# A change to a kernel

A Trainium2 kernel in Tile. Each change is traced through the code before it is run; then its result is given, and at the end why.

## The inputs

From the reference program:

~~~python
D_MODEL = 1024
BATCH = 1
SEQ = 512
DEPTH = 2
CHUNK = 64
Q_BLOCK = 128
PLE_DIM = 256
MIX_WIDTH = D_MODEL // 2
POOL_WINDOWS = (2, 4, 8, 16)
POOL_GROUPS = len(POOL_WINDOWS)
POOL_GROUP_DIM = MIX_WIDTH // POOL_GROUPS
CONV_WIDTH = 3
ATTN_HEADS = 4
ATTN_HEAD_DIM = MIX_WIDTH // (2 * ATTN_HEADS)
ATTN_V_DIM = 2 * ATTN_HEAD_DIM
ATTN_QK_WIDTH = ATTN_HEADS * 2 * ATTN_HEAD_DIM
ATTN_V_WIDTH = ATTN_HEADS * ATTN_V_DIM
N_BRANCHES = 3
D_IN = 4 * MIX_WIDTH + 2 * ATTN_QK_WIDTH + ATTN_V_WIDTH + N_BRANCHES * D_MODEL
D_FF = 4 * D_MODEL
EPS = 1e-6
NEG_INF = -1e30
DEPTH_2 = 1
ROPE_THETA = 500000.0
NEG = -1e30
MLA_HEADS = 8
MLA_NOPE = 64
MLA_ROPE = 32
MLA_QK = MLA_NOPE + MLA_ROPE
MLA_V = 64
MLA_Q_LORA = 768
MLA_KV_LORA = 256
NSA_HEADS = 8
NSA_KV_GROUPS = 2
NSA_REP = NSA_HEADS // NSA_KV_GROUPS
NSA_HEAD = 64
NSA_ROT = NSA_HEAD // 4
CMP_LEN = 32
CMP_STRIDE = 16
CMP_HIDDEN = 256
SEL_LEN = 64
SEL_TOP = 8
SEL_Q_BLOCK = 64
WINDOW = 256
N_NSA_BRANCH = 3
N_BRANCH = 2
def setup_inputs(seed=0):
    out = dict(first_inputs(seed))
    for name, value in second_inputs(seed + 1).items():
        if name != "x":
            out[name + "_2"] = value
    return out
def setup_inputs(seed=0):
    import zlib
    import numpy as np
    out = dict(_drawn_inputs(seed))
    spreads = {}
    factors = {'lam_q1': 6.374,
     'lam_q2': 4.282,
     'norm_ple_g': 3.674,
     'ada_b_2': 7.103,
     'norm1_gain_2': 8.0,
     'mla_q_a_gain_2': 8.0,
     'mla_w_q_b_2': 7.754,
     'mla_kv_a_gain_2': 22.473,
     'mla_q_gain_2': 8.0,
     'mla_k_gain_2': 8.0,
     'nsa_q_gain_2': 8.0,
     'nsa_kc_gain_2': 8.0,
     'nsa_ks_gain_2': 35.486,
     'nsa_kw_gain_2': 30.709,
     'cmp_pos_k_2': 8.0,
     'cmp_w1_k_2': 8.0,
     'cmp_w2_k_2': 8.0,
     'cmp_pos_v_2': 8.0,
     'cmp_w1_v_2': 4.433,
     'cmp_w2_v_2': 3.607,
     'norm2_gain_2': 8.0}
    for name, (base, spread) in spreads.items():
        noise = np.random.default_rng([zlib.crc32(name.encode()), seed]).standard_normal(out[name].shape)
        drawn = base * np.exp(spread * noise) if base else spread * noise
        out[name] = __import__('jax').numpy.asarray(drawn.astype(out[name].dtype))
    for name, factor in factors.items():
        out[name] = (out[name] * factor).astype(out[name].dtype)
    return out
~~~

## The kernel

This version passes the check below. Parts that the changes do not touch are left out, as marked.

~~~python
import math
from contextlib import ExitStack
import concourse.bass as bass
import concourse.tile as tile
from concourse import mybir
from concourse._compat import with_exitstack
F32 = mybir.dt.float32
F32R = mybir.dt.float32r
I32 = mybir.dt.int32
AF = mybir.ActivationFunctionType
ALU = mybir.AluOpType
AX = mybir.AxisListType
PSUM = bass.MemoryType.PSUM
EPS = 1e-6
NEG = -1e30
T = 512
NT = 4
KD = 8
UC = 1024
C1 = [("g_mix", 8), ("g_mlp", 8), ("g_ple", 8), ("pool_s", 4), ("conv", 12), ("qg", 1), ("kg", 1), ("sub", 1)]
C2 = [("n1", 8), ("n2", 8), ("qa", 6), ("kva", 2), ("mq", 1), ("mk", 1), ("nq", 1), ("ks", 1), ("kw", 1), ("ada_b", 48)]
ROWS = [("mq_r", 32), ("mk_r", 32), ("ga", 96), ("gb", 96), ("kc_r", 64), ("pos_k", 32), ("pos_v", 32)]
CONST = [("ident", 128), ("causal", 128), ("window", 128), ("chunk", 128), ("cmpm", 128), ("rowok", 1), ("cnt", 16), ("sel", 256), ("inv", 24)]
def _offsets(spec, base=0):
    out = {}
    for n, w in spec:
        out[n] = (base, w)
        base += w
    return out, base
@with_exitstack
def model_kernel(ctx: ExitStack, tc: tile.TileContext, d: dict, out: bass.AP):
    nc = tc.nc
    pe, act, dve, pool, sp = nc.tensor, nc.scalar, nc.vector, nc.gpsimd, nc.sync
    cp = ctx.enter_context(tc.tile_pool(name="cp", bufs=1))
    qp = ctx.enter_context(tc.tile_pool(name="qp", bufs=2))
    wp = ctx.enter_context(tc.tile_pool(name="wp", bufs=2))
    tp = ctx.enter_context(tc.tile_pool(name="tp", bufs=2))
    sm = ctx.enter_context(tc.tile_pool(name="sm", bufs=4))
    dram = ctx.enter_context(tc.tile_pool(name="dram", bufs=1, space=bass.MemoryType.DRAM))
    ps = ctx.enter_context(tc.tile_pool(name="ps", bufs=2, space=PSUM))
    QB = {"u": 4, "qk": 4, "v": 2, "yc": 2, "yab": 2, "m": 2}
    def quad(tag, dt=F32R, name=None):
        return qp.tile([128, 4, T], dt, tag=tag, bufs=QB[tag], name=name or f"q_{tag}")
    def tmp(w=528, name="tmp"):
        return tp.tile([128, 528], F32, tag="tmp", bufs=5, name=name)
    def small(w, name="s"):
        return sm.tile([128, w], F32, tag=f"s{w}", bufs=6, name=f"{name}{w}")
    def acc(name="acc"):
        return ps.tile([128, T], F32, tag="acc", bufs=3, name=name)
    def psT(name="T"):
        return ps.tile([128, T], F32, tag="T", bufs=2, name=name)
    def psS(name="S"):
        return ps.tile([128, T], F32, tag="S", bufs=2, name=name)
    def psP(name="P"):
        return ps.tile([128, T], F32, tag="P", bufs=1, name=name)
    def f(ap):
        return ap.bitcast(F32)
    co, ncst = _offsets(CONST)
    cst = cp.tile([128, ncst], F32, name="cst")
    sp.dma_start(cst, d["cst"])
    def C(n):
        return cst[:, co[n][0] : co[n][0] + co[n][1]]
    c1o, n1 = _offsets(C1)
    c2o, n2 = _offsets(C2)
    cols = cp.tile([128, 2 * n1 + n2], F32, name="cols")
    sp.dma_start(cols, d["cols"])
    def col(layer, n, j=0, w=1):
        if layer < 2:
            b = layer * n1 + c1o[n][0] + j
        else:
            b = 2 * n1 + c2o[n][0] + j
        return cols[:, b : b + w]
    ro, nrow = _offsets(ROWS)
    rows = cp.tile([128, nrow], F32, name="rows")
    sp.dma_start(rows, d["rows"])
    def row(n):
        return rows[:, ro[n][0] : ro[n][0] + ro[n][1]]
    ident = C("ident")
    mk = cp.tile([128, 4, 128], F32R, name="mk")
    act.activation(mk, cst[:, 0:512].rearrange("p (a b) -> p a b", a=4), AF.Copy)
    identR, causalR, windowR, chunkR = (mk[:, i, :] for i in range(4))
    h = []
    def load_h(src):
        q = [quad("m", F32, name=f"h{j}") for j in range(2)]
        h[:] = [q[k // 4][:, k % 4, :] for k in range(KD)]
        for k in range(KD):
            sp.dma_start(h[k], src[k])
    load_h(d["xT"])
    home = [d["xT"]] + [dram.tile([KD, 128, T], F32, name=f"hd{j}") for j in range(2)]
    class W:
        def __init__(self, src, ncols):
            self.p = []
            for a in range(0, ncols, UC):
                w = min(UC, ncols - a)
                raw = wp.tile([128, UC], F32, tag="raw", bufs=3, name="raw")
                sp.dma_start(raw[:, :w], src[:, a : a + w])
                hi = wp.tile([128, UC], F32R, tag="whi", bufs=2, name="whi")
                lo = wp.tile([128, UC], F32R, tag="wlo", bufs=2, name="wlo")
                act.activation(hi[:, :w], raw[:, :w], AF.Copy)
                dve.tensor_sub(lo[:, :w], raw[:, :w], f(hi)[:, :w])
                self.p.append((hi, lo))
        def hi(self, a, w):
            return self.p[a // UC][0][:, a % UC : a % UC + w]
        def lo(self, a, w):
            return self.p[a // UC][1][:, a % UC : a % UC + w]
    def fm(out_ps, w, base, kts, hs, ls, start=True, stop=True):
        n = len(kts)
        for j, k in enumerate(kts):
            a = w.hi(base + j * 128, 128)
            pe.matmul(out_ps, a, hs(k), start=start and j == 0, stop=False)
            pe.matmul(out_ps, a, ls(k), start=False, stop=False)
        for j, k in enumerate(kts):
            pe.matmul(out_ps, w.lo(base + j * 128, 128), hs(k), start=False, stop=stop and j == n - 1)
    def tm(units, per, width, nk, hs, ls):
        o = [acc(), acc(), acc(), psP()]
        k = 0
        for src in units:
            w = W(src, per * width)
            for a in range(per):
                for t in range(NT):
                    s = slice(t * 128, t * 128 + 128)
                    pe.matmul(o[t][:, :width], hs(k)[:, s], w.hi(a * width, width), start=k == 0, stop=False)
                    pe.matmul(o[t][:, :width], hs(k)[:, s], w.lo(a * width, width), start=False, stop=False)
                    pe.matmul(o[t][:, :width], ls(k)[:, s], w.hi(a * width, width), start=False, stop=k == nk - 1)
                k += 1
        return o
    def split(hi, lo, src, scale=None):
        if scale is None:
            act.activation(hi, src, AF.Copy)
            dve.tensor_sub(lo, src, f(hi))
        else:
            act.activation(hi, src, AF.Copy, scale=scale)
            dve.scalar_tensor_tensor(out=lo, in0=src, scalar=scale, in1=f(hi), op0=ALU.mult, op1=ALU.subtract)
    def rsqrt(ss, w, inv_n, p=128):
        a = small(w, "ra")[:p]
        dve.tensor_scalar(a, ss, inv_n, EPS, op0=ALU.mult, op1=ALU.add)
        y = small(w, "ry")[:p]
        u = small(w, "ru")[:p]
        dve.tensor_scalar(u.bitcast(I32), a.bitcast(I32), 1, None, op0=ALU.logical_shift_right)
        dve.tensor_scalar(y.bitcast(I32), u.bitcast(I32), -1.0, float(0x5F3759DF), op0=ALU.mult, op1=ALU.add)
        for _ in range(3):
            dve.scalar_tensor_tensor(out=u, in0=y, scalar=-0.5, in1=y, op0=ALU.mult, op1=ALU.mult)
            dve.tensor_mul(u, u, a)
            dve.scalar_tensor_tensor(out=y, in0=u, scalar=1.5, in1=y, op0=ALU.add, op1=ALU.mult)
        return y
    def sumsq_step(box, src, first):
        if first:
            box.append(tp.tile([128, T], F32, tag="ss", bufs=1, name="ss"))
            act.activation(box[0], src, AF.Square)
        else:
            q = tmp()[:, :T]
            act.activation(q, src, AF.Square)
            dve.tensor_add(box[0], box[0], q)
    def tok_cols(box, inv_n, p_rows=128):
        t = psT()
        for j in range(NT):
            pe.transpose(t[:, j * 128 : j * 128 + 128], box[0][:, j * 128 : j * 128 + 128], ident)
        ss = small(4)
        dve.tensor_reduce(ss, t.rearrange("p (a b) -> p a b", a=NT), axis=AX.X, op=ALU.add)
        return rsqrt(ss, 4, inv_n)
    def tok_bcast(rc):
        t = psT()
        for j in range(NT):
            pe.transpose(t[:, j * 128 : j * 128 + 128], rc[:, j : j + 1].to_broadcast([128, 128]), ident)
        R = tp.tile([128, T], F32, tag="R", bufs=1, name="R")
        act.activation(R, t, AF.Copy)
        return R
    class Norm:
        def __init__(self, layer, gname):
            self.layer, self.g = layer, gname
            self.q = [quad("u", name=f"u{j}") for j in range(4)]
            self.box = []
        def hs(self, k):
            return self.q[k // 4][:, k % 4, :]
        def ls(self, k):
            return self.q[2 + k // 4][:, k % 4, :]
        def step(self, k):
            split(self.hs(k), self.ls(k), h[k], col(self.layer, self.g, k))
            sumsq_step(self.box, h[k], k == 0)
        def finish(self):
            self.rc = tok_cols(self.box, 1.0 / 1024)
            self.R = tok_bcast(self.rc)
    ang = cp.tile([128, 5, 24], F32, name="ang")
    posi = cp.tile([128, 5], I32, name="posi")
    sp.dma_start(posi, d["pos"])
    posf = cp.tile([128, 5], F32, name="posf")
    dve.tensor_copy(posf, posi)
    for j in range(5):
        dve.tensor_scalar(ang[:, j, :], C("inv"), posf[:, j : j + 1], None, op0=ALU.mult)
    turn = cp.tile([128, 5, 24], F32, name="turn")
    BIG = 12582912.0
# ... lines 192 to 197 left out
    for cw in (CW1, CW2, CW3):
        dve.scalar_tensor_tensor(out=ang, in0=turn, scalar=-cw, in1=ang, op0=ALU.mult, op1=ALU.add)
    dve.tensor_scalar(ang, ang, 3.1415925, -3.1415925, op0=ALU.min, op1=ALU.max)
    cosT = cp.tile([128, 5, 24], F32, name="cosT")
    sinT = cp.tile([128, 5, 24], F32, name="sinT")
    act.activation(sinT, ang, AF.Sin)
    act.activation(ang, ang, AF.Abs)
    dve.tensor_scalar(ang, ang, -1.0, math.pi / 2, op0=ALU.mult, op1=ALU.add)
    act.activation(cosT, ang, AF.Sin)
    mod = cp.tile([128, 48], F32, name="mod")
    ctile = cp.tile([128, 1024], F32, name="ctile")
    sp.dma_start(ctile, d["c"])
    ct2 = wp.tile([128, UC], F32, tag="raw", bufs=3, name="ct2")
    act.activation(ct2[:, :1024], ctile, AF.Tanh, scale=0.5)
    dve.scalar_tensor_tensor(out=ctile, in0=ct2[:, :1024], scalar=1.0, in1=ctile, op0=ALU.add, op1=ALU.mult)
    dve.tensor_scalar(ctile, ctile, 0.5, None, op0=ALU.mult)
    ada_left = list(range(48))
    def ada_step(n=1):
        for _ in range(min(n, len(ada_left))):
            j = ada_left.pop(0)
            w = wp.tile([128, UC], F32, tag="raw", bufs=3, name="adaw")
            sp.dma_start(w[:, :1024], d["ada"][j])
            dve.scalar_tensor_tensor(
                out=w[:, :1024], in0=w[:, :1024], scalar=1.0, in1=ctile, op0=ALU.mult, op1=ALU.mult,
                accum_out=mod[:, j : j + 1],
            )
    def softmax_part(S, nk, E, sums, off=0):
        m = small(1, "mx")
        dve.tensor_reduce(m, S[:, off:nk], axis=AX.X, op=ALU.max, negate=True)
        act.activation(E[:, off:nk], S[:, off:nk], AF.Exp, bias=m, accum_out=sums)
    def newE():
        return tp.tile([128, T], F32, tag="E", bufs=3, name="E")
    def transposed(E, lo_k, nk):
        t = psT()
        for b in range(lo_k, nk):
            s = slice(b * 128, b * 128 + 128)
            pe.transpose(t[:, s], E[:, s], ident)
        ah = tp.tile([128, T], F32R, tag="ath", bufs=2, name="ath")
        al = tp.tile([128, T], F32R, tag="atl", bufs=2, name="atl")
        s = slice(lo_k * 128, nk * 128)
        split(ah[:, s], al[:, s], t[:, s])
        return ah, al
    norm = Norm(0, "g_mix")
    for k in range(KD):
        norm.step(k)
    for L in range(2):
        lam_init = 0.8 - 0.6 * math.exp(-0.3 * L)
        norm.finish()
        u, R, rc = norm, norm.R, norm.rc
        lamt = tmp()[:, :256]
        sp.dma_start(lamt, d["lam"][L])
        lv = lamt.rearrange("p (a b c) -> p a b c", a=2, b=2)
        lp = tmp()[:, :128].rearrange("p (a c) -> p a c", a=2)
# ... lines 251 to 254 left out
        lam = cp.tile([128, 1], F32, name=f"lam{L}")
        dve.tensor_sub(lam, le[:, 0:1], le[:, 1:2])
        dve.tensor_scalar(lam, lam, lam_init, None, op0=ALU.add)
        qg8 = cp.tile([128, 1], F32, name=f"qg8{L}")
        dve.tensor_scalar(qg8, col(L, "qg"), 0.125, None, op0=ALU.mult)
        subg = cp.tile([128, 1], F32, name=f"subg{L}")
        dve.tensor_scalar(subg, col(L, "sub"), 1.0 - lam_init, None, op0=ALU.mult)
        qk = {}
        for ci, nm in enumerate("qk"):
            o = tm([d["qkv"][L, ci, j] for j in range(4)], 2, 512, 8, u.hs, u.ls)
            th, tl = quad("qk", name=nm + "h"), quad("qk", name=nm + "l")
            g = qg8 if nm == "q" else col(L, "kg")
            for t in range(NT):
                z = tmp()[:, :T]
                q = tmp()[:, :T]
                act.activation(q, o[t], AF.Square, scale=rc[:, t : t + 1])
                act.activation(z, o[t], AF.Copy, scale=rc[:, t : t + 1])
                ss = small(8)
                dve.tensor_reduce(ss, q.rearrange("p (a b) -> p a b", a=8), axis=AX.X, op=ALU.add)
                rs = rsqrt(ss, 8, 1.0 / 64)
                zv = z.rearrange("p (a b) -> p a b", a=8)
                dve.tensor_tensor(out=zv, in0=zv, in1=rs.unsqueeze(2).to_broadcast([128, 8, 64]), op=ALU.mult)
                tt = psT()
                for hh in range(4):
# ... lines 279 to 285 left out
        for t in range(NT):
            split(vh[:, t, :], vl[:, t, :], o[t], rc[:, t : t + 1])
        ych, ycl = quad("yc", name="ych"), quad("yc", name="ycl")
        for i in range(NT):
            nk = (i + 1) * 128
            qs = slice(i * 128, i * 128 + 128)
            o = psP()
            for hh in range(4):
                sums = small(2, "sums")
                Es = []
                for b in range(2):
                    r = slice(64 * b, 64 * b + 64)
                    S = psS()
                    pe.matmul(S[:, :nk], qh[r, hh, qs], kh[r, hh, :nk], start=True, stop=False)
                    pe.matmul(S[:, :nk], qh[r, hh, qs], kl[r, hh, :nk], start=False, stop=False)
                    pe.matmul(S[:, :nk], ql[r, hh, qs], kh[r, hh, :nk], start=False, stop=False)
                    pe.matmul(S[:, qs], identR, chunkR, start=False, stop=True)
                    E = newE()
                    softmax_part(S, nk, E, sums[:, b : b + 1])
# ... lines 305 to 312 left out
                ah, al = transposed(Es[0], 0, i + 1)
                ov = o[:, hh * 128 : hh * 128 + 128]
                for b in range(i + 1):
                    ks = slice(b * 128, b * 128 + 128)
                    vs = slice(hh * 128, hh * 128 + 128)
                    pe.matmul(ov, ah[:, ks], vh[:, b, vs], start=b == 0, stop=False)
                    pe.matmul(ov, ah[:, ks], vl[:, b, vs], start=False, stop=False)
                    pe.matmul(ov, al[:, ks], vh[:, b, vs], start=False, stop=b == i)
            q = tmp()[:, :T]
            act.activation(q, o, AF.Square)
# ... lines 323 to 326 left out
            dve.tensor_tensor(
                out=y.rearrange("p (a b) -> p a b", a=4), in0=o.rearrange("p (a b) -> p a b", a=4),
                in1=rs.unsqueeze(2).to_broadcast([128, 4, 128]), op=ALU.mult,
            )
            tt = psT()
            for hh in range(4):
                pe.transpose(tt[:, hh * 128 : hh * 128 + 128], y[:, hh * 128 : hh * 128 + 128], ident)
            split(ych[:, :, qs], ycl[:, :, qs], tt.rearrange("p (a b) -> p a b", a=4), subg)
        def proj(n):
            w = W(d["wfm"][L, n], 1024)
            o = acc()
            fm(o, w, 0, range(8), u.hs, u.ls)
            return o
        yah, yal = quad("yab", name="yah"), quad("yab", name="yal")
        pw = W(d["pw"][L], 512)
        for g, win in enumerate((2, 4, 8, 16)):
            o = proj(g)
            a = tmp()
            pool.memset(a[:, :16], 0.0)
            dve.tensor_mul(a[:, 16:], o, R)
            cur, width = a, 1
            while width < win:
                nxt = tmp()
                dve.tensor_add(nxt[:, 2 * width - 1 :], cur[:, 2 * width - 1 :], cur[:, width - 1 : 528 - width])
                cur, width = nxt, 2 * width
            fix = small(16, "fix")
            dve.tensor_mul(fix[:, :win], cur[:, 16 : 16 + win], C("cnt")[:, :win])
            dve.tensor_sub(fix[:, :win], fix[:, :win], a[:, 16 : 16 + win])
            dve.scalar_tensor_tensor(out=cur[:, 16:], in0=cur[:, 16:], scalar=1.0 / win, in1=a[:, 16:], op0=ALU.mult, op1=ALU.subtract)
            dve.tensor_copy(cur[:, 16 : 16 + win], fix[:, :win])
            ph = tp.tile([128, T], F32R, tag="ath", bufs=2, name="ph")
            pl = tp.tile([128, T], F32R, tag="atl", bufs=2, name="pl")
            split(ph, pl, cur[:, 16:])
            o2 = acc()
            pe.matmul(o2, pw.hi(g * 128, 128), ph, start=True, stop=False)
            pe.matmul(o2, pw.hi(g * 128, 128), pl, start=False, stop=False)
            pe.matmul(o2, pw.lo(g * 128, 128), ph, start=False, stop=True)
            split(yah[:, g, :], yal[:, g, :], o2, col(L, "pool_s", g))
        m = [quad("m", F32, name=f"m{j}") for j in range(2)]
        def branch(bi, yh, yl, last):
            for n2_ in range(4):
                gates = []
                for a in range(2):
                    n = 2 * n2_ + a
                    o = proj(16 + bi * 8 + n)
                    z = tp.tile([128, T], F32, tag="gate", bufs=2, name="gate")
                    dve.tensor_mul(z, o, R)
                    act.activation(z, z, AF.Tanh, scale=0.5)
                    gates.append(z)
                w = W(d["wbr"][L, bi, n2_], 1024)
                for a in range(2):
                    n = 2 * n2_ + a
                    o = acc()
                    fm(o, w, a * 512, range(4), lambda k: yh[:, k, :], lambda k: yl[:, k, :])
                    mv = m[n // 4][:, n % 4, :]
                    if bi == 0:
                        dve.scalar_tensor_tensor(out=mv, in0=gates[a], scalar=1.0, in1=o, op0=ALU.add, op1=ALU.mult)
                    else:
                        dve.scalar_tensor_tensor(out=gates[a], in0=gates[a], scalar=1.0, in1=o, op0=ALU.add, op1=ALU.mult)
                        dve.tensor_add(mv, mv, gates[a])
                    if last:
                        split(mq[n // 4][:, n % 4, :], mq[2 + n // 4][:, n % 4, :], mv, 0.5)
        branch(0, yah, yal, False)
        ybh, ybl = quad("yab", name="ybh"), quad("yab", name="ybl")
        for g in range(4):
# ... lines 392 to 396 left out
            z = tmp()
            pool.memset(z[:, :2], 0.0)
            dve.tensor_mul(z[:, 2 : 2 + T], z1[:, :T], R)
            y = tmp()[:, :T]
            act.activation(y, z[:, 2 : 2 + T], AF.Copy, scale=col(L, "conv", 2 * 4 + g))
            dve.scalar_tensor_tensor(out=y, in0=z[:, 1 : 1 + T], scalar=col(L, "conv", 4 + g), in1=y, op0=ALU.mult, op1=ALU.add)
            dve.scalar_tensor_tensor(out=y, in0=z[:, 0:T], scalar=col(L, "conv", g), in1=y, op0=ALU.mult, op1=ALU.add)
            ob = proj(8 + g)
            dve.tensor_mul(y, y, R)
            dve.tensor_mul(y, y, ob)
            split(ybh[:, g, :], ybl[:, g, :], y)
        branch(1, ybh, ybl, False)
        mq = [quad("qk", name=f"mq{j}") for j in range(4)]
        branch(2, ych, ycl, True)
        load_h(home[L])
        norm = Norm(L, "g_mlp")
        for n in range(KD):
            w = W(d["wo"][L, n], 1024)
            o = acc()
            fm(o, w, 0, range(8), lambda k: mq[k // 4][:, k % 4, :], lambda k: mq[2 + k // 4][:, k % 4, :])
            dve.tensor_add(h[n], h[n], o)
            norm.step(n)
        norm.finish()
        u, R = norm, norm.R
# ... lines 421 to 423 left out
        for half in range(2):
            hd = [quad("qk", name="hd") for _ in range(4)] + [quad("v", name="hd") for _ in range(2)] + [quad("yc", name="hd") for _ in range(2)]
            for n in range(16):
                w = W(d["up"][L, half * 16 + n], 1024)
                o = acc()
                fm(o, w, 0, range(8), u.hs, u.ls)
                a = tmp()[:, :T]
                act.activation(a, o, AF.Relu)
                dve.tensor_mul(a, a, o)
                split(hd[n // 4][:, n % 4, :], hd[4 + n // 4][:, n % 4, :], a)
                ada_step()
            if half:
                nxt = Norm(L, "g_ple")
            for n in range(KD):
                o = acc()
                for c in range(2):
                    w = W(d["down"][L, half, n, c], 1024)
                    fm(
                        o, w, 0, range(c * 8, c * 8 + 8),
                        lambda k: hd[k // 4][:, k % 4, :], lambda k: hd[4 + k // 4][:, k % 4, :],
                        start=c == 0, stop=c == 1,
                    )
# ... lines 446 to 448 left out
                if half:
                    nxt.step(n)
        norm = nxt
        norm.finish()
        u, R = norm, norm.R
        pq = quad("yab", name="pq")
        for k in range(2):
            t = tmp()[:, :T]
            sp.dma_start(t, d["pT"][L, k])
            split(pq[:, k, :], pq[:, 2 + k, :], t)
        if L == 0:
            nxt = Norm(1, "g_mix")
        else:
            nxt, box = None, []
        for n4 in range(2):
            pj = W(d["ple"][L, n4], 1024)
            for a in range(4):
                n = 4 * n4 + a
                w = W(d["pg"][L, n], 1024)
                o = acc()
                fm(o, w, 0, range(8), u.hs, u.ls)
                z = tp.tile([128, T], F32, tag="gate", bufs=2, name="gate")
                dve.tensor_mul(z, o, R)
                act.activation(z, z, AF.Tanh, scale=0.5)
                o2 = acc()
                fm(o2, pj, a * 256, range(2), lambda k: pq[:, k, :], lambda k: pq[:, 2 + k, :])
                dve.scalar_tensor_tensor(out=z, in0=z, scalar=1.0, in1=o2, op0=ALU.add, op1=ALU.mult)
                dve.scalar_tensor_tensor(out=h[n], in0=z, scalar=0.5, in1=h[n], op0=ALU.mult, op1=ALU.add)
                sp.dma_start(home[L + 1][n], h[n])
                if nxt:
                    nxt.step(n)
                else:
                    sumsq_step(box, h[n], n == 0)
        norm = nxt
    ada_step(48)
    dve.tensor_add(mod, mod, col(2, "ada_b", 0, 48))
    a1 = cp.tile([128, 8], F32, name="a1")
    dve.scalar_tensor_tensor(out=a1, in0=mod[:, 8:16], scalar=1.0, in1=col(2, "n1", 0, 8), op0=ALU.add, op1=ALU.mult)
    a2 = cp.tile([128, 8], F32, name="a2")
    dve.scalar_tensor_tensor(out=a2, in0=mod[:, 32:40], scalar=1.0, in1=col(2, "n2", 0, 8), op0=ALU.add, op1=ALU.mult)
    mqg = cp.tile([128, 1], F32, name="mqg")
    dve.tensor_scalar(mqg, col(2, "mq"), 96 ** -0.5, None, op0=ALU.mult)
    nqg = cp.tile([128, 1], F32, name="nqg")
    dve.tensor_scalar(nqg, col(2, "nq"), 0.125, None, op0=ALU.mult)
    class Modulated:
        def __init__(self, box, a, sh):
            R = tok_bcast(tok_cols(box, 1.0 / 1024))
            self.q = [quad("u", name=f"u{j}") for j in range(4)]
            for k in range(KD):
                t = tmp()[:, :T]
                dve.tensor_mul(t, h[k], R)
                dve.tensor_scalar(t, t, a[:, k : k + 1], mod[:, sh + k : sh + k + 1], op0=ALU.mult, op1=ALU.add)
                split(self.hs(k), self.ls(k), t)
        def hs(self, k):
            return self.q[k // 4][:, k % 4, :]
        def ls(self, k):
            return self.q[2 + k // 4][:, k % 4, :]
    u = Modulated(box, a1, 0)
    def proj2(n):
        w = W(d["w2fm"][n], 1024)
        o = acc()
        fm(o, w, 0, range(8), u.hs, u.ls)
        return o
    cq = [quad("qk", name=f"c{j}") for j in range(4)]
    def ch(k):
        return cq[k // 4][:, k % 4, :]
    def cl(k):
        return cq[2 + k // 4][:, k % 4, :]
    rcs = []
    for n0, nn, nm in ((0, 6, "qa"), (6, 2, "kva")):
        box = []
        for n in range(nn):
            o = proj2(n0 + n)
            split(ch(n0 + n), cl(n0 + n), o, col(2, nm, n))
            sumsq_step(box, o, n == 0)
        y = tok_cols(box, 1.0 / (128 * nn))
        keep = cp.tile([128, 4], F32, name=f"rc_{nm}")
# ... lines 526 to 528 left out
    G = cp.tile([128, 4, 24], F32, name="G")
    kpe = cp.tile([128, 4, 32], F32, name="kpe")
    pess = cp.tile([128, 4], F32, name="pess")
    vnsa = quad("v", name="vnsa")
    vn = vnsa.rearrange("p t (a b c) -> p t a b c", a=4, b=2)
    o = tm([d["w2c"][j] for j in range(4)], 2, 312, 8, u.hs, u.ls)
    def rope(dst, src, c, s, shape):
        hw = shape[-1]
        w = tmp()[:, : 2 * shape[0] * hw].rearrange("p (x a b) -> p x a b", x=2, a=shape[0])
# ... lines 538 to 560 left out
    for half in range(2):
# ... lines 562 to 608 left out
        for i in range(NT):
# ... lines 610 to 613 left out
            for hh in range(4):
                S = psS()
# ... lines 616 to 619 left out
                E = newE()
# ... lines 621 to 632 left out
            dve.tensor_reduce(yv, o.rearrange("p (a c b) -> p a b c", a=4, c=2), axis=AX.X, op=ALU.add)
            dve.tensor_tensor(out=yv, in0=yv, in1=rr.unsqueeze(2).to_broadcast([128, 4, 64]), op=ALU.mult)
            tt = psT()
            for c in range(2):
                pe.transpose(tt[:, c * 128 : c * 128 + 128], y[:, c * 128 : c * 128 + 128], ident)
            split(
                ymh[:, 2 * half : 2 * half + 2, qs], yml[:, 2 * half : 2 * half + 2, qs],
                tt[:, :256].rearrange("p (a b) -> p a b", a=2),
# ... lines 641 to 643 left out
    for ci in range(2):
        o = tm([d["w2ab"][ci, j] for j in range(4)], 2, 384, 8, u.hs, u.ls)
        for t in range(NT):
            z = tmp()[:, :384]
            q = tmp()[:, :384]
            act.activation(q, o[t][:, :384], AF.Square)
            act.activation(z, o[t][:, :384], AF.Copy)
            ss = small(6)
            dve.tensor_reduce(ss, q.rearrange("p (a b) -> p a b", a=6), axis=AX.X, op=ALU.add)
            rs = rsqrt(ss, 6, 1.0 / 64)
            zv = z.rearrange("p (a b) -> p a b", a=6)
            dve.tensor_tensor(out=zv, in0=zv, in1=rs.unsqueeze(2).to_broadcast([128, 6, 64]), op=ALU.mult)
            zr = zv[:, :, 0:16]
            dve.tensor_tensor(out=zr, in0=zr, in1=row("gb" if ci else "ga").rearrange("p (a b) -> p a b", a=6), op=ALU.mult)
            rope(zr, zr, cosT[:, t, 16:24], sinT[:, t, 16:24], (6, 8))
            tt = psT()
            for hh in range(3):
                pe.transpose(tt[:, hh * 128 : hh * 128 + 128], z[:, hh * 128 : hh * 128 + 128], ident)
            s = slice(t * 128, t * 128 + 128)
            tv = tt[:, :384].rearrange("p (a b) -> p a b", a=3)
            if ci == 0:
                split(nqh[:, 0:3, s], nql[:, 0:3, s], tv, nqg)
            else:
                split(nqh[:, 3, s], nql[:, 3, s], tv[:, 0], nqg)
                split(nkq[:, 0, s], nkq[:, 2, s], tv[:, 1], col(2, "ks"))
                split(nkq[:, 1, s], nkq[:, 3, s], tv[:, 2], col(2, "kw"))
    kcb = cp.tile([128, 2, 64], F32R, name="kcb")
    pool.memset(f(kcb), 0.0)
    vcb = quad("v", name="vcb")[:, 0:2, :]
    vcv = vcb.rearrange("p g (r c e) -> p g r c e", r=4, c=2)
    pool.memset(f(vcb), 0.0)
    def fold(o, w, name):
        t = tmp()[:64, :w]
        act.activation(t, o[64:128, :w], AF.Copy)
        z = tmp()[:64, :w]
        dve.tensor_add(z, t, o[0:64, :w])
        return z
    for which in range(2):
        o = proj2(8 + which)
        xs = quad("m", name="xs")
        x = xs.rearrange("p a b -> p (a b)").rearrange("p (j c s) -> p j c s", j=16, c=2)
        X = wp.tile([128, UC], F32, tag="raw", bufs=3, name="X").rearrange("p (j g n) -> p j g n", j=16, g=2)
        pool.memset(X[:, :, :, 31:32], 0.0)
        pr = row("pos_k" if which == 0 else "pos_v").rearrange("p (a j) -> p a j", a=2)
        ov = o.rearrange("p (n j a) -> p a j n", j=8, a=2)
        for g in range(2):
            for par in range(2):
                gs = slice(64 * g, 64 * g + 64)
                for jj in range(2):
                    dve.tensor_tensor(
                        out=X[64 * par : 64 * par + 64, 8 * jj : 8 * jj + 8, g, 0:31], in0=ov[gs, par, :, jj : jj + 31],
                        in1=pr[gs, par, 8 * jj : 8 * jj + 8].unsqueeze(2).to_broadcast([64, 8, 31]), op=ALU.add,
                    )
        Xf = X.rearrange("p j g n -> p j (g n)")
        act.activation(x[:, :, 0, :], Xf, AF.Copy)
        dve.tensor_sub(x[:, :, 1, :], Xf, f(x[:, :, 0, :]))
        xl = xs.rearrange("p a b -> p (a b)").rearrange("p (j c) -> p j c", j=16)
        o = psP()
        for j4 in range(4):
            w = W(d["w1"][which, j4], 1024)
            for j in range(4):
                jj = 4 * j4 + j
                pe.matmul(o[:, :256], xl[:, jj, :], w.hi(j * 256, 256), start=jj == 0, stop=False)
                pe.matmul(o[:, :256], xl[:, jj, :], w.lo(j * 256, 256), start=False, stop=jj == 15)
        z = fold(o, 256, "hid")
        th = tmp()[:64, :256]
        act.activation(th, z, AF.Tanh, scale=0.5)
        dve.scalar_tensor_tensor(out=z, in0=th, scalar=1.0, in1=z, op0=ALU.add, op1=ALU.mult)
        tt = psT()
        for c in range(2):
            pe.transpose(tt[:, c * 64 : c * 64 + 64], z[:, c * 128 : c * 128 + 128], ident[:64, :64])
        hsx = tp.tile([128, T], F32R, tag="ath", bufs=2, name="hs")[:, :256].rearrange("p (a b c) -> p a b c", a=2, b=2)
        split(hsx[:, :, 0, :], hsx[:, :, 1, :], tt[:, :128].rearrange("p (a b) -> p a b", a=2), 0.5)
        w = W(d["wc2"][which], 128)
        o = psP()
        for c in range(2):
            lt = hsx[:, c, :, :].rearrange("p a b -> p (a b)")
            pe.matmul(o[:, :64], lt, w.hi(c * 64, 64), start=c == 0, stop=False)
            pe.matmul(o[:, :64], lt, w.lo(c * 64, 64), start=False, stop=c == 1)
        z = fold(o, 64, "kc")
        if which == 0:
            q = tmp()[:64, :64]
            ss = small(1, "kcs")
            act.activation(q, z, AF.Square, accum_out=ss[:64])
            rs = rsqrt(ss[:64], 1, 1.0 / 64, p=64)
            kd = tmp()[:64, :128]
            dve.tensor_scalar(kd[:, :64], z, rs, None, op0=ALU.mult)
            dve.tensor_mul(kd[:, :64], kd[:, :64], row("kc_r")[:64])
            kr = kd[:, 0:16].unsqueeze(1)
            rope(kr, kr, cosT[:64, 4, 16:24], sinT[:64, 4, 16:24], (1, 8))
            dve.tensor_copy(kd[:, 64:128], kd[:, :64])
            tt = psT()
            pe.transpose(tt[:, :64], kd, ident[:64, :64])
            for g in range(2):
                rs_, cs_ = slice(64 * g, 64 * g + 64), slice(32 * g, 32 * g + 32)
                split(kcb[rs_, 0, cs_], kcb[rs_, 1, cs_], tt[rs_, cs_])
        else:
            for g in range(2):
                tt = psT()
                pe.matmul(tt[:, :64], C("sel")[:64, g * 128 : g * 128 + 128], z, start=True, stop=True)
                for r in range(4):
                    rs_ = slice(32 * r, 32 * r + 32)
                    split(vcv[rs_, g, r, 0, :], vcv[rs_, g, r, 1, :], tt[rs_, :64])
    ynh, ynl = quad("yab", name="ynh"), quad("yab", name="ynl")
    for i in range(NT):
        nk = (i + 1) * 128
        w0 = max(0, i - 2) * 128
        qs = slice(i * 128, i * 128 + 128)
        S = psS()
        for r in range(4):
# ... lines 754 to 780 left out
        for g in range(2):
# ... lines 782 to 785 left out
            for r in range(4):
                for br in range(2):
                    k0 = 0 if br == 0 else w0
                    S = psS()
# ... lines 790 to 795 left out
                    E = newE()
# ... lines 797 to 821 left out
    for bi, (yh, yl) in enumerate(((ymh, yml), (ynh, ynl))):
        if bi == 1:
            mq = [quad("qk", name=f"mq{j}") for j in range(4)]
        for n2_ in range(4):
            gates = []
            for a in range(2):
                o = proj2(10 + bi * 8 + 2 * n2_ + a)
                z = tp.tile([128, T], F32, tag="gate", bufs=2, name="gate")
# ... lines 830 to 852 left out
    for part, (k0, kn_) in enumerate(((0, 16), (16, 6))):
        hd = [quad("qk", name="hd") for _ in range(4)] + [quad("v", name="hd") for _ in range(2)] + [quad("yc", name="hd") for _ in range(2)]
        for n in range(kn_):
# ... lines 856 to 858 left out
            z = tp.tile([128, T], F32, tag="gate", bufs=2, name="gate")
# ... lines 860 to 878 left out
def layout(inputs):
# ... lines 880 to 882 left out
    def fmu(w):
        K, N = w.shape
        return w.reshape(K // 128, 128, N // 128, 128).transpose(2, 1, 0, 3).reshape(N // 128, 128, K)
    def tmu(w, per):
        K, N = w.shape
        return w.reshape(K // 128 // per, per, 128, N).transpose(0, 2, 1, 3).reshape(K // 128 // per, 128, per * N)
    def colsof(v):
        return v.reshape(-1, 128).T
# ... lines 891 to 897 left out
    def pairs(w):
        x = fmu(w)
        return x.reshape(4, 2, 128, 512).transpose(0, 2, 1, 3).reshape(4, 128, 1024)
# ... lines 901 to 909 left out
    for l in range(2):
        c += [colsof(g["norm_mix_g"][l]), colsof(g["norm_mlp_g"][l]), colsof(g["norm_ple_g"][l]), colsof(g["pool_scale"][l])]
        c += [colsof(g["conv_w"][l].reshape(-1))]
        c += [np.tile(g["q_norm_g"][l], 2)[:, None], np.tile(g["k_norm_g"][l], 2)[:, None], g["sub_norm_g"][l][:, None]]
# ... lines 914 to 917 left out
    for n in ("nsa_q_gain_2", "nsa_ks_gain_2", "nsa_kw_gain_2"):
        c += [np.tile(np.concatenate([one(16), g[n][0][16:]]), 2)[:, None]]
# ... lines 920 to 922 left out
    r = [g["mla_q_gain_2"][0][64:], g["mla_k_gain_2"][0][64:], np.tile(q, 6), np.concatenate([np.tile(q, 2), np.tile(ks, 2), np.tile(kw, 2)])]
    r += [g["nsa_kc_gain_2"][0]]
    r = [np.broadcast_to(x[None], (128, x.size)) for x in r]
    for n in ("cmp_pos_k_2", "cmp_pos_v_2"):
        r += [np.tile(g[n][0].reshape(16, 2, 64).transpose(2, 1, 0).reshape(64, 32), (2, 1))]
# ... lines 928 to 953 left out
    pt[:64, 4] = np.tile(pos[ends], 2)
# ... lines 955 to 974 left out
def kernel(**inputs):
    import concourse.bacc as bacc
    import numpy as np
    from concourse.bass_utils import run_bass_kernel_spmd
    arrays = layout(inputs)
    nc = bacc.Bacc("TRN2", target_bir_lowering=False, num_devices=1)
    d = {n: nc.dram_tensor(n, a.shape, mybir.dt.from_np(a.dtype), kind="ExternalInput").ap() for n, a in arrays.items()}
    out = nc.dram_tensor("out", (8, 128, T), F32, kind="ExternalOutput").ap()
    with tile.TileContext(nc) as tc:
        model_kernel(tc, d, out)
    r = run_bass_kernel_spmd(nc, [arrays], core_ids=[0])
    return np.ascontiguousarray(r.results[0]["out"].reshape(1024, T).T)[None]
~~~

## The check

Each version is built for the chip and then run in the instruction-level simulator with its race detector on. The run must end, and the outputs must be finite and agree with the reference within bounds. A version can fail by a data race, a semaphore race, a deadlock, NaN or inf, wrong values, a read of memory that it has not written, or a refusal by the build. The simulator fills memory that was never written with NaN and refuses most reads of bytes that still belong to an earlier tile. Tile gives a tile its slot at its first write; tiles of one tag take their slots in the order in which the code first writes them, while other ready work may be reordered; a deadlock over slots is found when the kernel is built. The race detector takes semaphore waits and drains, with what follows from them, as order. Queue order serves between TensorE's matmuls and transposes, except in the row-tile case below; on another engine it does not order a compute instruction's write after an earlier compute instruction's read, whatever the distance. It also counts as data races, when nothing orders them, two engines on one PSUM bank and 32-partition quadrant, reads included; two matmuls from different row tiles of one tiling mode into one bank and quadrant; and two Pool instructions in which different Q7 cores both read or both write the same 16 partitions, the cores being counted from each operand's start partition. A wait on an engine's compute instruction covers its earlier compute instructions. Most reads of SBUF or PSUM bytes last written under another tensor's name are refused, padding included.

## Change 1, to the kernel above

~~~diff
--- before.py
+++ after.py
@@ -16,7 +16,7 @@
 T = 512
 NT = 4
 KD = 8
-UC = 1024
+UC = 512
 C1 = [("g_mix", 8), ("g_mlp", 8), ("g_ple", 8), ("pool_s", 4), ("conv", 12), ("qg", 1), ("kg", 1), ("sub", 1)]
 C2 = [("n1", 8), ("n2", 8), ("qa", 6), ("kva", 2), ("mq", 1), ("mk", 1), ("nq", 1), ("ks", 1), ("kw", 1), ("ada_b", 48)]
 ROWS = [("mq_r", 32), ("mk_r", 32), ("ga", 96), ("gb", 96), ("kc_r", 64), ("pos_k", 32), ("pos_v", 32)]
@@ -88,34 +88,37 @@
     load_h(d["xT"])
     home = [d["xT"]] + [dram.tile([KD, 128, T], F32, name=f"hd{j}") for j in range(2)]
     class W:
-        def __init__(self, src, ncols):
+        def __init__(self, src, ncols, width=128):
             self.p = []
-            for a in range(0, ncols, UC):
-                w = min(UC, ncols - a)
-                raw = wp.tile([128, UC], F32, tag="raw", bufs=3, name="raw")
+            self.step = UC // width * width
+            for a in range(0, ncols, self.step):
+                w = min(self.step, ncols - a)
+                raw = wp.tile([128, UC], F32, tag="raw", bufs=4, name="raw")
                 sp.dma_start(raw[:, :w], src[:, a : a + w])
-                hi = wp.tile([128, UC], F32R, tag="whi", bufs=2, name="whi")
-                lo = wp.tile([128, UC], F32R, tag="wlo", bufs=2, name="wlo")
+                hi = wp.tile([128, UC], F32R, tag="whi", bufs=3, name="whi")
+                lo = wp.tile([128, UC], F32R, tag="wlo", bufs=3, name="wlo")
                 act.activation(hi[:, :w], raw[:, :w], AF.Copy)
                 dve.tensor_sub(lo[:, :w], raw[:, :w], f(hi)[:, :w])
                 self.p.append((hi, lo))
         def hi(self, a, w):
-            return self.p[a // UC][0][:, a % UC : a % UC + w]
+            return self.p[a // self.step][0][:, a % self.step : a % self.step + w]
         def lo(self, a, w):
-            return self.p[a // UC][1][:, a % UC : a % UC + w]
+            return self.p[a // self.step][1][:, a % self.step : a % self.step + w]
     def fm(out_ps, w, base, kts, hs, ls, start=True, stop=True):
         n = len(kts)
-        for j, k in enumerate(kts):
-            a = w.hi(base + j * 128, 128)
-            pe.matmul(out_ps, a, hs(k), start=start and j == 0, stop=False)
-            pe.matmul(out_ps, a, ls(k), start=False, stop=False)
-        for j, k in enumerate(kts):
-            pe.matmul(out_ps, w.lo(base + j * 128, 128), hs(k), start=False, stop=stop and j == n - 1)
+        for c in range(0, n, 4):
+            part = list(enumerate(kts))[c : c + 4]
+            for j, k in part:
+                a = w.hi(base + j * 128, 128)
+                pe.matmul(out_ps, a, hs(k), start=start and j == 0, stop=False)
+                pe.matmul(out_ps, a, ls(k), start=False, stop=False)
+            for j, k in part:
+                pe.matmul(out_ps, w.lo(base + j * 128, 128), hs(k), start=False, stop=stop and j == n - 1)
     def tm(units, per, width, nk, hs, ls):
         o = [acc(), acc(), acc(), psP()]
         k = 0
         for src in units:
-            w = W(src, per * width)
+            w = W(src, per * width, width)
             for a in range(per):
                 for t in range(NT):
                     s = slice(t * 128, t * 128 + 128)
@@ -204,22 +207,24 @@
     act.activation(ang, ang, AF.Abs)
     dve.tensor_scalar(ang, ang, -1.0, math.pi / 2, op0=ALU.mult, op1=ALU.add)
     act.activation(cosT, ang, AF.Sin)
-    mod = cp.tile([128, 48], F32, name="mod")
+    mod2 = cp.tile([128, 2, 48], F32, name="mod2")
     ctile = cp.tile([128, 1024], F32, name="ctile")
     sp.dma_start(ctile, d["c"])
-    ct2 = wp.tile([128, UC], F32, tag="raw", bufs=3, name="ct2")
-    act.activation(ct2[:, :1024], ctile, AF.Tanh, scale=0.5)
-    dve.scalar_tensor_tensor(out=ctile, in0=ct2[:, :1024], scalar=1.0, in1=ctile, op0=ALU.add, op1=ALU.mult)
+    for j in range(2):
+        cv = ctile[:, j * 512 : j * 512 + 512]
+        ct2 = tmp()[:, :512]
+        act.activation(ct2, cv, AF.Tanh, scale=0.5)
+        dve.scalar_tensor_tensor(out=cv, in0=ct2, scalar=1.0, in1=cv, op0=ALU.add, op1=ALU.mult)
     dve.tensor_scalar(ctile, ctile, 0.5, None, op0=ALU.mult)
-    ada_left = list(range(48))
+    ada_left = [(a, j) for j in range(48) for a in range(2)]
     def ada_step(n=1):
         for _ in range(min(n, len(ada_left))):
-            j = ada_left.pop(0)
-            w = wp.tile([128, UC], F32, tag="raw", bufs=3, name="adaw")
-            sp.dma_start(w[:, :1024], d["ada"][j])
+            a, j = ada_left.pop(0)
+            w = wp.tile([128, UC], F32, tag="raw", bufs=4, name="adaw")
+            sp.dma_start(w, d["ada"][j][:, a * UC : a * UC + UC])
             dve.scalar_tensor_tensor(
-                out=w[:, :1024], in0=w[:, :1024], scalar=1.0, in1=ctile, op0=ALU.mult, op1=ALU.mult,
-                accum_out=mod[:, j : j + 1],
+                out=w, in0=w, scalar=1.0, in1=ctile[:, a * UC : a * UC + UC], op0=ALU.mult, op1=ALU.mult,
+                accum_out=mod2[:, a, j : j + 1],
             )
     def softmax_part(S, nk, E, sums, off=0):
         m = small(1, "mx")
@@ -338,7 +343,11 @@
             fm(o, w, 0, range(8), u.hs, u.ls)
             return o
         yah, yal = quad("yab", name="yah"), quad("yab", name="yal")
-        pw = W(d["pw"][L], 512)
+        pwr = tmp()[:, :T]
+        sp.dma_start(pwr, d["pw"][L])
+        pwh = tp.tile([128, T], F32R, tag="pwh", bufs=1, name="pwh")
+        pwl = tp.tile([128, T], F32R, tag="pwl", bufs=1, name="pwl")
+        split(pwh, pwl, pwr)
         for g, win in enumerate((2, 4, 8, 16)):
             o = proj(g)
             a = tmp()
@@ -354,13 +363,13 @@
             dve.tensor_sub(fix[:, :win], fix[:, :win], a[:, 16 : 16 + win])
             dve.scalar_tensor_tensor(out=cur[:, 16:], in0=cur[:, 16:], scalar=1.0 / win, in1=a[:, 16:], op0=ALU.mult, op1=ALU.subtract)
             dve.tensor_copy(cur[:, 16 : 16 + win], fix[:, :win])
-            ph = tp.tile([128, T], F32R, tag="ath", bufs=2, name="ph")
-            pl = tp.tile([128, T], F32R, tag="atl", bufs=2, name="pl")
+            ph = tp.tile([128, T], F32R, tag="ph", bufs=1, name="ph")
+            pl = tp.tile([128, T], F32R, tag="pl", bufs=1, name="pl")
             split(ph, pl, cur[:, 16:])
             o2 = acc()
-            pe.matmul(o2, pw.hi(g * 128, 128), ph, start=True, stop=False)
-            pe.matmul(o2, pw.hi(g * 128, 128), pl, start=False, stop=False)
-            pe.matmul(o2, pw.lo(g * 128, 128), ph, start=False, stop=True)
+            pe.matmul(o2, pwh[:, g * 128 : g * 128 + 128], ph, start=True, stop=False)
+            pe.matmul(o2, pwh[:, g * 128 : g * 128 + 128], pl, start=False, stop=False)
+            pe.matmul(o2, pwl[:, g * 128 : g * 128 + 128], ph, start=False, stop=True)
             split(yah[:, g, :], yal[:, g, :], o2, col(L, "pool_s", g))
         m = [quad("m", F32, name=f"m{j}") for j in range(2)]
         def branch(bi, yh, yl, last):
@@ -431,7 +440,7 @@
                 act.activation(a, o, AF.Relu)
                 dve.tensor_mul(a, a, o)
                 split(hd[n // 4][:, n % 4, :], hd[4 + n // 4][:, n % 4, :], a)
-                ada_step()
+                ada_step(2)
             if half:
                 nxt = Norm(L, "g_ple")
             for n in range(KD):
@@ -461,7 +470,6 @@
         else:
             nxt, box = None, []
         for n4 in range(2):
-            pj = W(d["ple"][L, n4], 1024)
             for a in range(4):
                 n = 4 * n4 + a
                 w = W(d["pg"][L, n], 1024)
@@ -470,8 +478,9 @@
                 z = tp.tile([128, T], F32, tag="gate", bufs=2, name="gate")
                 dve.tensor_mul(z, o, R)
                 act.activation(z, z, AF.Tanh, scale=0.5)
+                pj = W(d["ple"][L, n4][:, a * 256 : a * 256 + 256], 256)
                 o2 = acc()
-                fm(o2, pj, a * 256, range(2), lambda k: pq[:, k, :], lambda k: pq[:, 2 + k, :])
+                fm(o2, pj, 0, range(2), lambda k: pq[:, k, :], lambda k: pq[:, 2 + k, :])
                 dve.scalar_tensor_tensor(out=z, in0=z, scalar=1.0, in1=o2, op0=ALU.add, op1=ALU.mult)
                 dve.scalar_tensor_tensor(out=h[n], in0=z, scalar=0.5, in1=h[n], op0=ALU.mult, op1=ALU.add)
                 sp.dma_start(home[L + 1][n], h[n])
@@ -480,7 +489,9 @@
                 else:
                     sumsq_step(box, h[n], n == 0)
         norm = nxt
-    ada_step(48)
+    ada_step(96)
+    mod = cp.tile([128, 48], F32, name="mod")
+    dve.tensor_add(mod, mod2[:, 0], mod2[:, 1])
     dve.tensor_add(mod, mod, col(2, "ada_b", 0, 48))
     a1 = cp.tile([128, 8], F32, name="a1")
     dve.scalar_tensor_tensor(out=a1, in0=mod[:, 8:16], scalar=1.0, in1=col(2, "n1", 0, 8), op0=ALU.add, op1=ALU.mult)
@@ -682,21 +693,22 @@
         o = proj2(8 + which)
         xs = quad("m", name="xs")
         x = xs.rearrange("p a b -> p (a b)").rearrange("p (j c s) -> p j c s", j=16, c=2)
-        X = wp.tile([128, UC], F32, tag="raw", bufs=3, name="X").rearrange("p (j g n) -> p j g n", j=16, g=2)
-        pool.memset(X[:, :, :, 31:32], 0.0)
         pr = row("pos_k" if which == 0 else "pos_v").rearrange("p (a j) -> p a j", a=2)
         ov = o.rearrange("p (n j a) -> p a j n", j=8, a=2)
-        for g in range(2):
-            for par in range(2):
-                gs = slice(64 * g, 64 * g + 64)
-                for jj in range(2):
+        for jj in range(2):
+            X = tmp()[:, :T].rearrange("p (j g n) -> p j g n", j=8, g=2)
+            pool.memset(X[:, :, :, 31:32], 0.0)
+            js = slice(8 * jj, 8 * jj + 8)
+            for g in range(2):
+                for par in range(2):
+                    gs = slice(64 * g, 64 * g + 64)
                     dve.tensor_tensor(
-                        out=X[64 * par : 64 * par + 64, 8 * jj : 8 * jj + 8, g, 0:31], in0=ov[gs, par, :, jj : jj + 31],
-                        in1=pr[gs, par, 8 * jj : 8 * jj + 8].unsqueeze(2).to_broadcast([64, 8, 31]), op=ALU.add,
+                        out=X[64 * par : 64 * par + 64, :, g, 0:31], in0=ov[gs, par, :, jj : jj + 31],
+                        in1=pr[gs, par, js].unsqueeze(2).to_broadcast([64, 8, 31]), op=ALU.add,
                     )
-        Xf = X.rearrange("p j g n -> p j (g n)")
-        act.activation(x[:, :, 0, :], Xf, AF.Copy)
-        dve.tensor_sub(x[:, :, 1, :], Xf, f(x[:, :, 0, :]))
+            Xf = X.rearrange("p j g n -> p j (g n)")
+            act.activation(x[:, js, 0, :], Xf, AF.Copy)
+            dve.tensor_sub(x[:, js, 1, :], Xf, f(x[:, js, 0, :]))
         xl = xs.rearrange("p a b -> p (a b)").rearrange("p (j c) -> p j c", j=16)
         o = psP()
         for j4 in range(4):
~~~

### Trace

1. Hunks in the diff's order.
 - `UC` goes from 1024 to 512: every `raw`, `whi`, `wlo` slot falls from 4096 to 2048 bytes per partition.
 - `W` gets `width` and `self.step`; `raw` has 4 slots, `whi` and `wlo` 3 each.
 - `fm` runs in groups of four k tiles, hi then lo in each group; `tm` passes `width`.
 - `mod` becomes `mod2` [128,2,48]; `ct2` moves to tag `tmp`; `ada_step` works on halves.
 - `pw` becomes `pwr` (`tmp`) with `pwh`, `pwl`; `ph`, `pl` get their own one-slot tags.
 - `ada_step(2)`; `pj` is loaded per `a` at 256 columns; `ada_step(96)` and a later `mod`.
 - `X` becomes two `tmp` tiles, one per `jj`.

2. Indexing in `W`. The default gives `step = 512 // 128 * 128 = 512`. With 1024 columns there are two pieces, at 0 and 512. In `fm` with n = 8 and base 0, j = 3 reads columns 384:512 of piece 0, and j = 4 has a = 512, which gives piece 1, columns 0:128. j = 7 reads 384:512 of piece 1. In `branch`, base 512 with four tiles lands wholly in piece 1. In `w1`, `w.hi(j * 256, 256)` for j = 0..3 gives pieces 0, 0, 1, 1. `wc2` has one piece of 128 columns.

3. Could a `tm` unit straddle a piece? Width 512 gives step 512 and two pieces. Width 384 gives step 384: pieces [0,384) and [384,768), with a = 1 reading piece 1 from 0. Width 312 gives step 312, and the second piece starts at 312. Each `a * width` is therefore a piece boundary. Only `:w` of each slot is written, and only `:w` is read, so no unwritten tail is touched.

4. Could three `whi` slots deadlock? For `W` with two pieces, the order of first writes is hi0, lo0, hi1, lo1. Take three successive `proj` calls: pieces A0, A1, B0 fill the slots; B1 needs A0 released. A0's last reader is the group c = 0 lo loop of A's `fm`, issued before any matmul of B and dependent only on A0 and the activations. B1 then gets its slot. C0 needs A1, read last by A's group c = 4, again earlier. The old `fm` order would have kept piece 0's lo waiting behind all hi reads of piece 1, still with two pieces live, so grouping only frees it sooner.

5. Which places keep one `W` alive while another is made? In the PLE loop, `w` is used up by `fm(o, w, ...)` before `pj = W(...)`; `pj` is one piece and is used at once. The old `pj` would have spanned four `w` loads and is gone. `pw` spanned four `proj(g)` calls and is now outside `wp`. In `branch`, both `proj` calls precede `w = W(d["wbr"]...)`. In the `down` loop each `w` is consumed before the next. The `W` uses in left-out lines cannot be checked here.

6. Do the `fm` flags still form one accumulation group? n = 8: `start` holds only at j = 0, c = 0; `stop` only at j = 7 in the last lo loop. n = 2: one group, `stop` at j = 1. In `down`, c = 1 has start False and continues the bank. The PSUM page of the Trainium skill says the first matmul clears the bits and the others add, so a changed order of terms alters only rounding. Every product hi·hs, hi·ls and lo·hs still occurs once per j.

7. The ada halves. `ada_left` is (0,0), (1,0), (0,1), ..., 96 entries. `a, j = ada_left.pop(0)` unpacks in that order. `ada_step(2)` runs 16 × 2 × 2 = 64 times, asking for 128, so all 96 are finished; `ada_step(96)` then does nothing. Each entry reads `d["ada"][j]` columns a·512..a·512+512 and the same columns of `ctile`, and writes `mod2[:, a, j]`. All 96 columns are written before `dve.tensor_add(mod, mod2[:, 0], mod2[:, 1])`. The sum over 1024 is the sum of the halves. `adaw` is filled in full width by the DMA, so `in0=w` reads no stale bytes. Same-engine order for the read after write comes from Tile's generated semaphores.

8. Is `mod` read before it exists? `Modulated.__init__` and `a1`, `a2` read it later; the closure finds it by then. `ct2` per half: written by ScalarE as `tanh(cv/2)`, read by VectorE, which overwrites `cv` only after; the final multiplication by 0.5 covers both halves.

9. `pwr` is a `tmp`. With win = 16 the loop holds `a` plus four `nxt` (widths 1, 2, 4, 8), exactly five slots. Does `pwr` make a sixth? Its last read is the `tensor_sub` in `split(pwh, pwl, pwr)`, before the loop, which waits for its DMA and the hi copy. It is released with nothing from the loop needed. `d["pw"][L]` must be [128,512] for the full DMA; four groups of 128 columns fit that, though the shape is made in `layout`, which is left out.

10. One-slot `ph`, `pl`: iteration g + 1 writes `ph` after the three matmuls of g, whose operands `pwh`, `pwl`, `ph`, `pl` are already there. `o2` has an `acc` slot of three: `proj(g)` is read into `a` before `o2`. No cycle arises. `pwh` for L = 1 waits for L = 0's last such matmul, long issued. Slices g·128..g·128+128 end at 512.

11. `X`: [128, 8, 2, 32] is 512 elements of a 528 slot. The memset writes n = 31; the four tensor_tensor calls per `jj` write n = 0..30 for both halves of partitions and both g. Every element that `Xf` reads is written. For jj = 1, `ov[..., 1:32]` and `pr[..., 8:16]` match the old rows 8..15. `x[:, 8:16, 0, :]` is [128, 8, 64], as is `Xf`. Over both trips `x` is filled, so `xl[:, jj, :]` is written for all 16. The Pool memset touches SBUF only, and Tile orders it after the slot's earlier readers. Inputs are one PSUM and one SBUF operand, both starting at partition 64g.

12. Space. `wp`: old 3·4096 + 2·4096 + 2·4096 = 28672; new 4·2048 + 3·2048 + 3·2048 = 20480. New `tp` tags: 4·2048 = 8192. The two cancel exactly. `mod2` adds 384. The visible total after the change is near 131072 (`qp`) + 41280 (`tp`) + 20480 (`wp`) + about 16500 (`cp`) + about 1300 (`sm`), about 210700, against about 208 KiB. About 2.1 KB remains, less whatever left-out lines allocate, so the full total cannot be formed. Growth is 384 bytes.

13. Weighing. No printed line gives a fault. The riskiest new access is the second weight piece waiting in three slots; it is closed by `for c in range(0, n, 4)`, which ends piece 0's reads before piece 1's, with no two multi-piece `W` live together in printed code. What remains are a left-out double `W` and the thin SBUF margin. The forecast is a pass.

Verdict before the run: it passes the check (chance of passing: 83 in 100).

### Result

The version passed the check.

## Why change 1 passed

A near version deadlocked:

~~~text
DeadlockException: Deadlock detected!
Tile mod_14918 (needed by I-14919, InstTensorTensor from kernel.py::494) is waiting for a slot of tag 'mod' (without tag= or offset=, a tile's tag is its name) of pool 'cp' (bufs=1); all of that tag's slots are held by mod_119.
Tile whi_15055 (needed by I-15057, InstActivation from kernel.py::100) is waiting for a slot of tag 'whi' (without tag= or offset=, a tile's tag is its name) of pool 'wp' (bufs=3); all of that tag's slots are held by whi_15008, whi_15014, whi_15049.
[cut]
~~~

From that version to this one:

~~~diff
--- before.py
+++ after.py
@@ -208,5 +208,5 @@
     dve.tensor_scalar(ang, ang, -1.0, math.pi / 2, op0=ALU.mult, op1=ALU.add)
     act.activation(cosT, ang, AF.Sin)
-    mod2 = cp.tile([128, 2, 48], F32, name="mod")
+    mod2 = cp.tile([128, 2, 48], F32, name="mod2")
     ctile = cp.tile([128, 1024], F32, name="ctile")
     sp.dma_start(ctile, d["c"])
~~~

The place that the near version breaks is the pair of tiles that replaces the old single `mod`. `mod2 = cp.tile([128, 2, 48], F32, name="mod2")` lives in pool `cp`, which has `bufs=1`, and without `tag=` the message says a tile's tag is its name. The second tile, `mod = cp.tile([128, 48], F32, name="mod")`, gets its slot at its first write, `dve.tensor_add(mod, mod2[:, 0], mod2[:, 1])`, while that instruction still reads `mod2`. Two names give two one-slot tags, so both fit.

The near version differs in one line: it named the first tile `"mod"`. Its run shows `mod_14918` needed by I-14919 (InstTensorTensor) waiting for tag 'mod', whose slot is held by `mod_119`. That slot can be released only after its last reader, which is the same add: a cycle. The `whi` entry is likely a consequence: the weights loaded for `proj2` are held by matmuls that need `u`, and `Modulated` needs `mod`. The build found this, so nothing reached a chip.

The rest of the diff holds in the run too: pieces of `W` drain in groups of four in `fm`, and `pwr` and `X` use `tmp`. The rule comes from the message.

The trace in hindsight. Step 8 came nearest: it asks whether `mod` is "read before it exists" but not whether `mod` and `mod2` share a tag, the risk the near run shows. Step 13 ranks the second weight piece as the riskiest new access and does not weigh the shared name. Its claim that the wait "is closed by `for c in range(0, n, 4)`" is too strong: as step 4 says, the old order also has two pieces live, which three slots hold, and grouping only frees piece 0 sooner. Step 9's "holds `a` plus four `nxt` ... exactly five slots" is false: five are allocated, at most three are needed at once (`a`, `cur`, `nxt`). The pass settles space, the double-`W` doubt of left-out lines and the `d["pw"]` shape, on which steps 5, 9 and 12 rested.

To carry over. When a change splits a one-slot tile into a source and a result in the same `bufs=1` pool, check that their names (tags) differ, since the instruction that first writes the result still reads the source.
